# A change to a kernel

A Trainium2 kernel in raw Bass. Each change is traced through the code before it is run; then its result is given, and at the end why.

## The inputs

From the reference program:

~~~python
D_MODEL = 1024
BATCH = 1
SEQ = 256
DEPTH = 2
N_A_LAYERS = DEPTH // 2
N_B_LAYERS = DEPTH - N_A_LAYERS
D_FF = 4 * D_MODEL
NORM_EPS = 1e-6
RWKV_HEAD = 64
RWKV_HEADS = D_MODEL // RWKV_HEAD
D_DECAY_LORA = 64
D_AAA_LORA = 64
D_GATE_LORA = 160
GN_EPS = 64e-5
NSA_HEADS = 16
NSA_GROUPS = 4
NSA_HPG = NSA_HEADS // NSA_GROUPS
HEAD_DIM = 64
CMP_LEN = 32
CMP_STRIDE = 16
CMP_RATIO = CMP_LEN // CMP_STRIDE
SLC_LEN = 64
SLC_RATIO = SLC_LEN // CMP_STRIDE
TOP_N = 16
WINDOW = 512
PHI_HIDDEN = 128
Q_BLOCK = 64
N_KV_SLOTS = 6
FORCED_SCORE = 1e4
NEG_INF = -1e30
kernel_name = 'hybrid_rwkv7_nsa_yoco'
~~~

The reference program's inputs, by name, type and shape:

~~~text
x: float32 [1, 256, 1024]
c: float32 [1, 1024]
ada_w: float32 [2, 1024, 6144]
ada_b: float32 [2, 6144]
norm_g: float32 [2, 4, 1024]
mlp_up: float32 [2, 1024, 4096]
mlp_down: float32 [2, 4096, 1024]
rw_mu: float32 [1, 6, 1024]
rw_r: float32 [1, 1024, 1024]
rw_k: float32 [1, 1024, 1024]
rw_v: float32 [1, 1024, 1024]
rw_o: float32 [1, 1024, 1024]
rw_w0: float32 [1, 1024]
rw_wa: float32 [1, 1024, 64]
rw_wb: float32 [1, 64, 1024]
rw_a0: float32 [1, 1024]
rw_aa: float32 [1, 1024, 64]
rw_ab: float32 [1, 64, 1024]
rw_ga: float32 [1, 1024, 160]
rw_gb: float32 [1, 160, 1024]
rw_kk: float32 [1, 1024]
rw_ka: float32 [1, 1024]
rw_rk: float32 [1, 16, 64]
rw_lng: float32 [1, 1024]
rw_lnb: float32 [1, 1024]
kv_norm_g: float32 [1024]
kv_ada_w: float32 [1024, 2048]
kv_ada_b: float32 [2048]
kv_w: float32 [1024, 1536]
cmp_pos_k: float32 [32, 64]
cmp_pos_v: float32 [32, 64]
cmp_k_w1: float32 [2048, 128]
cmp_k_w2: float32 [128, 64]
cmp_v_w1: float32 [2048, 128]
cmp_v_w2: float32 [128, 64]
nsa_wqg: float32 [1, 1024, 1072]
nsa_wo: float32 [1, 1024, 1024]
~~~

## The kernel

This version passes the check below. Parts that the changes do not touch are left out, as marked.

~~~python
import numpy as np
import concourse.bass as bass
from concourse import mybir
from contextlib import ExitStack
F32 = mybir.dt.float32
F32R = mybir.dt.float32r
BF16 = mybir.dt.bfloat16
ALU = mybir.AluOpType
ACT = mybir.ActivationFunctionType
AX = mybir.AxisListType
P = 128
D = 1024
S = 256
DFF = 4096
KC = D // P
TB = S // P
H = 16
N = 64
NCH = S // N
G = 4
NCMP = 15
RING = 4
# ... lines 23 to 29 stand in the diff
        self.sem, self.n = sem, 0
    def next(self, k=1):
# ... lines 32 to 36 left out
    def do(self, ins):
        ins.then_inc(self.own.sem, 1)
        self.eng.wait_ge(self.own.sem, self.own.next())
    def tell(self, ins, tally):
        ins.then_inc(tally.sem, 1)
        self.eng.wait_ge(tally.sem, tally.next())
def scan_schedule():
    order = [(x, 0, h) for h in range(2) for x in ("prep", "turn")] + [("values", 0, 0), ("ada", 0, 0)]
    ada = 1
    per = ADA_PER_CHUNK
    for c in range(NCH):
# ... lines 48 to 52 left out
        for level in range(5):
            for x in "zp":
# ... lines 55 to 57 left out
                if x == "p":
                    for _ in range(2):
                        if ada < per * c + per:
                            order.append(("ada", ada, 0))
                            ada += 1
        assert not between
# ... lines 64 to 70 stand in the diff
    with ctx:
        base = 16512
        def at(name, shape, dt, kb):
            return nc.alloc_sbuf_tensor_at(name, shape, dt, offset=base + int(kb * KB))
        def sem(name):
            return ctx.enter_context(nc.semaphore(name))
# ... lines 77 to 79 left out
        R = 64
# ... lines 81 to 100 left out
        acc1 = at("acc1", [P, D], F32, R + 92)
# ... lines 102 to 116 left out
        acc = at("acc", [P, D], F32, 184.5)
        gt = [at(f"gt{i}", [P, D], F32, 188.5 + 4 * i) for i in range(2)]
# ... lines 119 to 121 left out
        ones = at("ones", [P, P], F32, C0 + .5)
# ... lines 123 to 127 left out
        pt1 = at("pt1", [P, 120], F32, C0 + 3.75)
        pt2 = at("pt2", [P, 112], F32, C0 + 4.25)
        pt3 = at("pt3", [P, 48], F32, C0 + 4.75)
        s16 = at("s16", [H, S], F32, C0 + 5)
        vec = at("vec", [P, 192], F32, C0 + 6)
        ps = ctx.enter_context(nc.psum_tensor("ps", [P, 8, 512], F32))
        def bank(b, n=1):
            return ps[:, b:b + n, :].rearrange("p b c -> p (b c)")
        MU = {n: 8 * i for i, n in enumerate("rwkvag")}
        W0, A0, KKC, KAC, RKC, LNG, LNB, KVG, CC = range(48, 120, 8)
        NG = 0
        KVB, POSK, POSV = 64, 80, 96
        names = ["gm", "sh", "omka", "cs", "neg", "gm2", "sh2", "gmkv", "shkv"]
        V = {n: vec[:, 8 * i:8 * i + 8] for i, n in enumerate(names)}
# ... lines 142 to 148 left out
        s_gate_bias = sem("gate_bias_loaded")
# ... lines 150 to 154 left out
        s_ada = sem("ada_piece_used")
        late_in = [sem(f"late_ada_loaded{i}") for i in range(LATE_RING)]
        s_late = sem("late_ada_piece_used")
# ... lines 158 to 162 left out
        s_cols_ps, s_cols = sem("ada_columns_psum"), sem("ada_columns")
# ... lines 164 to 169 left out
        s_kkraw, s_kksq, s_kkn_ps, s_kkstd, s_kkrs, s_kkb_ps, s_kkd = (
# ... lines 171 to 177 stand in the diff
        def w_piece(w, row, col):
            return ("W", w[row:row + 512, col:col + 512].rearrange("(k p) n -> p k n", p=P))
        def square(w):
            return [w_piece(w, 512 * kh, 512 * ch) for ch in range(2) for kh in range(2)]
# ... lines 182 to 191 stand in the diff
        def pair(name, shape, kb):
# ... lines 193 to 205 left out
        by_half = lambda name: [sem(f"{name}_{h}") for h in range(2)]
# ... lines 207 to 216 left out
        xr = at("xr", [P, TB, D], F32, R)
        xn = at("xn", [P, TB, D], F32, R + 8)
        ghi, glo = at("ghi", [P, KC, S], F32R, R + 16), at("glo", [P, KC, S], F32R, R + 24)
        hfull = at("hfull", [P, KC, S], F32, R + 32)
        sqF = at("sqF", [P, KC, S], F32, R + 8)
        zF = at("zF", [P, KC, S], F32, R + 40)
        nrow = [at("nrow0", [P, D], F32, R + 48), at("nrow1", [P, D], F32, R + 52)]
        pn = at("pn", [P, D], F32, R + 56)
        junk2 = at("junk2", [P, D], F32, R + 60)
        rs16 = at("rs16", [H, S], F32, R + 72)
        relu = at("relu", [P, 4, S], F32, R + 40)
# ... lines 228 to 245 stand in the diff
        pc = at("pc", [P, TB, H, 16], F32, R + 104)
# ... lines 247 to 268 left out
        n_mean_ps, n_cent, n_sq, n_var_ps, n_gstd, n_grstd, n_gb_ps, n_gn, n_aff, n_bb_ps, n_bv, n_z, n_zhi, n_zlo = (
# ... lines 270 to 272 left out
        n_nrow, n_gate_ps, n_gate = sem("norm_row_loaded"), sem("gate_psum"), sem("gate_ready")
# ... lines 274 to 280 stand in the diff
        n_wg, n_g_ps, n_gF, n_gt_ps, n_gates = (sem(n) for n in (
# ... lines 282 to 287 left out
        n_s_ps, n_nm, n_e, n_pr, n_pT_ps, n_pT, n_pcT, n_o_ps, n_o = (sem(n) for n in (
# ... lines 289 to 297 stand in the diff
        def place_feed_forward(layer):
            wu, wd = A["mlp_up"][layer], A["mlp_down"][layer]
            def up(g_):
                return [w_piece(wu, 512 * k, 512 * g_) for k in range(2)]
            def down(g_):
                return [w_piece(wd, 512 * g_, 512 * k) for k in range(2)]
            place(f"ff{layer}", up(0) + [x for g_ in range(1, 8) for x in up(g_) + down(g_ - 1)] + down(7))
        def up_at(layer, g_):
            return marks[f"ff{layer}"] + (4 * g_ - 2 if g_ else 0)
# ... lines 307 to 317 stand in the diff
        @block.sync
        def _(sp):
            col = lambda a: a.rearrange("(k p) -> k p", p=P)
            for n, at_row in (("c", CC), ("rw_w0", W0), ("rw_a0", A0), ("rw_kk", KKC)):
                sp.dma_start(rows1[at_row:at_row + 8, :], col(A[n][0])).then_inc(s_rows, 16)
            sp.dma_start(rows1[KVG:KVG + 8, :], col(A["kv_norm_g"])).then_inc(s_rows, 16)
            sp.dma_start(rows1[RKC:RKC + 8, :], A["rw_rk"][0].rearrange("(j e) n -> j (e n)", e=2)).then_inc(s_rows, 16)
            sp.dma_start(rows3[:, :], col(A["ada_b"][0])).then_inc(s_rows, 16)
            used = []
            w = a = 0
            for p, (kind, src) in enumerate(stream):
                if p >= RING:
                    k, n = used[p - RING]
                    if k == "A":
                        sp.wait_ge(s_ada, n + 1)
                    else:
                        sp.wait_ge(s_ws, n + 1)
# ... lines 335 to 337 left out
                used.append((kind, a if kind == "A" else w))
                if kind == "W" and w in LATE_AFTER:
# ... lines 340 to 345 stand in the diff
                      .then_inc(late_in[n % LATE_RING], 16)
                a, w = a + (kind == "A"), w + (kind == "W")
                if p == 7:
                    sp.dma_start(wa[:, :, :], A["rw_wa"][0].rearrange("(k p) n -> p k n", p=P)).then_inc(s_lora, 16)
                    sp.dma_start(aa[:, :, :], A["rw_aa"][0].rearrange("(k p) n -> p k n", p=P)).then_inc(s_lora, 16)
                    sp.dma_start(ga[:, :, :], A["rw_ga"][0].rearrange("(k p) n -> p k n", p=P)).then_inc(s_lora, 16)
                    sp.dma_start(wb[:, :], A["rw_wb"][0]).then_inc(s_lora, 16)
# ... lines 353 to 370 stand in the diff
            sp.wait_ge(n_out, 16 * TB)
        @block.gpsimd
        def _(pool):
            st = Steps(pool, c_pool)
            g = nc.gpsimd
            xlo_n = Tally(s_xlo)
# ... lines 377 to 384 stand in the diff
            st.do(g.memset(gnepsc, 64e-5))
            cst = Tally(s_const)
            st.tell(g.memset(ones[:, :], 1.0), cst)
# ... lines 388 to 413 left out
            pool.wait_ge(s_cols, 2)
# ... lines 415 to 442 left out
            pool.wait_ge(s_bk, NCH)
# ... lines 444 to 466 left out
            pool.wait_ge(s_y_ps, NCH)
            pool.wait_ge(s_bkt, 2 * NCH)
            pool.dma_start(xr[:, :, :], A["x"][0].rearrange("(b p) n -> p b n", p=P)).then_inc(n_xr, 16)
            def norm_row(dst, layer, which):
                pool.dma_start(dst[:, :], A["norm_g"][layer, which:which + 1, :].to_broadcast([P, D])).then_inc(n_nrow, 16)
            norm_row(nrow[0], 0, 1)
# ... lines 473 to 495 stand in the diff
                    if i == 0 or n % 2:
# ... lines 497 to 502 left out
            st.do(g.memset(kcmp[:, :, :, :], 0.0))
# ... lines 504 to 509 stand in the diff
            act.dma_start(rows1[0:48, :], A["rw_mu"][0].rearrange("i (k p) -> (i k) p", p=P)).then_inc(s_rows, 16)
            for n, at_row in (("rw_ka", KAC), ("rw_lng", LNG), ("rw_lnb", LNB)):
                act.dma_start(rows1[at_row:at_row + 8, :], col(A[n][0])).then_inc(s_rows, 16)
            act.dma_start(rows2[0:64, :], A["norm_g"].rearrange("l n (k p) -> (l n k) p", p=P)).then_inc(s_rows, 16)
            act.dma_start(rows2[KVB:KVB + 16, :], col(A["kv_ada_b"])).then_inc(s_rows, 16)
            act.dma_start(rows2[POSK:POSK + 16, :], A["cmp_pos_k"].rearrange("(a b) d -> a (b d)", b=2)).then_inc(s_rows, 16)
# ... lines 516 to 523 stand in the diff
                i = W_AT[q] % RING
                loaded(act, W_AT[q])
# ... lines 526 to 529 left out
            sc.activation(V["neg"], pt1[:, CC:CC + 8], ACT.Sigmoid).then_inc(s_sig_c, 1)
# ... lines 531 to 533 left out
            sc.activation(std, ss, ACT.Sqrt, scale=1.0 / D, bias=epsc).then_inc(s_ss, 1)
# ... lines 535 to 565 left out
            def projected(n, dst):
                act.wait_ge(s_ws, 2 * n + 2)
                sc.activation(dst, bank(2 * (n % 2), 2), ACT.Copy).then_inc(s_proj_ev, 1)
# ... lines 569 to 663 left out
            for h in range(2):
                act.wait_ge(n_gn, h + 1)
                for j in range(4 * h, 4 * h + 4):
                    ins = sc.activation(yF[:, j, :], yF[:, j, :], ACT.Identity, scale=pt1[:, LNG + j:LNG + j + 1],
                                        bias=pt1[:, LNB + j:LNB + j + 1])
# ... lines 669 to 731 left out
            kv0 = marks["kv"]
# ... lines 733 to 739 left out
            for br in range(2):
                weight_high(kv0 + 4 + 2 * br)
                act.wait_ge(s_ws, kv0 + 4 + 2 * br)
                b0 = 6 if br == 0 else 4
# ... lines 744 to 747 left out
                ins.then_inc(n_kv, 1)
# ... lines 749 to 751 left out
            q0 = marks["q"]
            act.wait_ge(n_g_ps, 1)
            sc.activation(gateF[:, :], ps[0:48, 0, 0:S], ACT.Sigmoid).then_inc(n_gF, 1)
            def q_half(n):
                act.wait_ge(s_ws, q0 + 2 * n + 2)
# ... lines 757 to 766 left out
            def exps(u):
# ... lines 768 to 772 left out
                for n in range(4):
                    src = bank(2 * (u % 2), tb + 1)[:, keys * n:keys * n + keys]
# ... lines 775 to 780 left out
            for u, (j, tb) in enumerate(UNITS):
# ... lines 782 to 784 left out
                if u >= 2:
                    act.wait_ge(n_o_ps, u - 1)
# ... lines 787 to 792 left out
            act.wait_ge(n_o, len(UNITS))
# ... lines 794 to 802 left out
        def _(v):
# ... lines 804 to 815 left out
            def ada_piece(a, dst, i, fresh):
                loaded(v, A_AT[a])
                for k in range(2):
                    src, c = raw[A_AT[a] % RING][:, D * k:D * k + D], V["cs"][:, 2 * i + k:2 * i + k + 1]
                    if fresh and i == 0 and k == 0:
                        ins = dv.tensor_scalar(dst[:, :], src, c, None, ALU.mult)
# ... lines 822 to 836 stand in the diff
                    v.wait_ge(s_ss, 1)
# ... lines 838 to 845 stand in the diff
                                       V["gm"][:, j:j + 1], V["sh"][:, j:j + 1], ALU.mult, ALU.add)
# ... lines 847 to 915 left out
            for c in range(NCH):
                for e in range(2):
                    rows, cols = slice(64 * e, 64 * e + 64), slice(N * c, N * c + N)
# ... lines 919 to 924 left out
            for what, c, h, *level in SCAN:
# ... lines 926 to 944 left out
                elif what == "p":
                    v.wait_ge(s_p_ps[h], 5 * c + level[0] + 1)
                    n = 2 if level[0] < 4 else 1
# ... lines 948 to 970 stand in the diff
                    st.do(dv.tensor_tensor(flat(wc), bank(6), flat(state), ALU.add))
                    if c:
                        v.wait_ge(s_state_sv, c)
                    st.tell(dv.tensor_tensor(state[:, :, :], wc[:, :, :],
                                             PL[:, c, :].unsqueeze(2).to_broadcast([P, KC, N]), ALU.mult), T["st"])
# ... lines 976 to 991 stand in the diff
            v.wait_ge(n_gb_ps, 1)
            for h in range(2):
                st.tell(dv.tensor_tensor(half(yF, h), half(yF, h), bank(4 + 2 * h, 2), ALU.mult), T["gn"])
# ... lines 995 to 1036 left out
            def feed_forward(layer):
                def hidden(g_):
                    u = g_ % 2
                    v.wait_ge(n_relu, 8 * layer + g_ + 1)
                    st.tell(dv.tensor_tensor(hid[:, :, :], relu[:, :, :], relu[:, :, :], ALU.mult), T["hfull"])
                    v.wait_ge(n_hhi, 8 * layer + g_ + 1)
                    st.tell(dv.tensor_tensor(hidlo[u][:, :, :], hid[:, :, :], hidhi[u][:, :, :].bitcast(F32), ALU.subtract),
                            T["hlo"])
# ... lines 1045 to 1052 stand in the diff
                                                      dst, ALU.mult, ALU.add)
                        st.tell(ins, T["late"]) if k else st.do(ins)
# ... lines 1055 to 1067 left out
            v.wait_ge(n_xr, 16)
# ... lines 1069 to 1092 stand in the diff
                    src = stk[:, i, :, :].rearrange("q g (n s) -> q s g n", s=16)[:, 0:16:2, :, h:h + NCMP]
# ... lines 1094 to 1105 left out
            st.do(dv.tensor_tensor(both(hx), both(hc), both(hc), ALU.mult))
# ... lines 1107 to 1113 stand in the diff
            v.wait_ge(n_hcT_ps, 1)
            st.tell(dv.tensor_copy(hcT[:, :, :], ps[:, 3, 0:P].rearrange("p (i n) -> p i n", i=2)[:, :, 0:60]), T["hcT"])
            def maxima(u):
                j, tb = UNITS[u]
                v.wait_ge(n_s_ps, u + 1)
                src = bank(2 * (u % 2), tb + 1).rearrange("p (n k) -> p n k", n=4)
# ... lines 1120 to 1124 left out
            for e in range(2):
# ... lines 1126 to 1131 stand in the diff
            v.wait_ge(n_masks, 2)
# ... lines 1133 to 1155 left out
            def o_copied(u):
                j, tb = UNITS[u]
                v.wait_ge(n_o_ps, u + 1)
                st.tell(dv.tensor_copy(oT[:, j, P * tb:P * tb + P], ps[:, 7, 0:P]), T["o"])
            for u, (j, tb) in enumerate(UNITS):
# ... lines 1161 to 1169 left out
                if u + 2 < len(UNITS):
                    maxima(u + 2)
            o_copied(len(UNITS) - 1)
# ... lines 1173 to 1181 stand in the diff
            mm = nc.tensor.matmul
# ... lines 1183 to 1188 left out
            for b in range(TB):
                pe.wait_ge(s_xhat, b + 1)
                for j in range(KC):
# ... lines 1192 to 1207 stand in the diff
                                                  (ga, xm3, P, 160, 7))):
# ... lines 1209 to 1232 left out
            def weights_by_x(q, m_out, hi, lo, k0, first, last):
                parts_ready(q)
                b = W_AT[q] % RING
                for m, out_ in enumerate(m_out):
                    for k in range(4):
                        cols = slice(P * m, P * m + P)
# ... lines 1239 to 1281 left out
            for what, c, h, *level in SCAN:
                par, js = c % 2, range(4 * h, 4 * h + 4)
                mine = [(j, e) for j in js for e in range(2)]
                if what == "prep":
                    if h == 0:
                        pe.wait_ge(s_bk, c + 1)
# ... lines 1288 to 1294 stand in the diff
                        rows, n = slice(64 * e, 64 * e + 64), j - 4 * h
# ... lines 1296 to 1303 left out
                elif what == "values":
                    pe.wait_ge(s_bkt, 2 * c + 2)
                    for j, e in heads:
                        rows = slice(64 * e, 64 * e + 64)
                        ins = mm(ps[64 - 64 * e:128 - 64 * e, 4, N * j:N * j + N], vF[rows, j, N * c:N * c + N], idc[rows, :],
# ... lines 1309 to 1317 stand in the diff
                        pe.wait_ge(s_zs[h], 5 * c)
# ... lines 1319 to 1380 left out
            def features(q, cols0, m_out, hi, lo, k0, first):
                b = W_AT[q] % RING
                for m, out_ in enumerate(m_out):
                    cols = slice(cols0 + P * m, cols0 + P * m + P)
# ... lines 1385 to 1391 left out
            def tokens(q, cols, outs, hi, lo, k0, first):
                b = W_AT[q] % RING
                for t, out_ in enumerate(outs):
                    rows = slice(P * t, P * t + P)
                    for k in range(4):
# ... lines 1397 to 1400 left out
                        ins = mm(out_, hi[:, k0 + k, rows], wlo[b][:, k, cols], start=False, stop=False,
                                 skip_group_check=True)
# ... lines 1403 to 1413 stand in the diff
            pe.wait_ge(s_zs[1], 5 * NCH)
            for j, out_ in enumerate(halves(0)):
# ... lines 1416 to 1432 stand in the diff
            def out_projection(q0, n_z_):
                for ch in range(2):
                    for kh in range(2):
                        q = q0 + 2 * ch + kh
                        parts_ready(q)
                        pe.wait_ge(n_zhi, n_z_ + kh + 1)
                        pe.wait_ge(n_zlo, n_z_ + kh + 1)
                        tokens(q, slice(0, 512), [ps[:, 2 * t + ch, :] for t in range(TB)], ghi, glo, 4 * kh,
                               lambda t: kh == 0).then_inc(s_ws, 1)
            out_projection(12, 0)
            norms = [0]
            def turned(b0):
                for b in range(TB):
                    norms[0] += 1
                    pe.wait_ge(n_xhat, norms[0])
                    for j in range(KC):
                        at_ = (j % 2) * S + P * b
                        ins = tr(ps[:, b0 + j // 2, at_:at_ + P], xn[:, b, P * j:P * j + P], ident[:, :])
                ins.then_inc(n_xT, 1)
            def h_ready(n, kh):
                pe.wait_ge(n_hi, 2 * n - 1 + kh)
                pe.wait_ge(n_lo, 2 * n - 1 + kh)
            def feed_forward(layer, n_h):
                def up(g_):
                    u, q = g_ % 2, up_at(layer, g_)
                    if 8 * layer + g_ > 1:
                        pe.wait_ge(n_relu, 8 * layer + g_ - 1)
                    outs = [ps[:, 4 + 2 * u + m // 2, (m % 2) * S:(m % 2) * S + S] for m in range(4)]
                    for kh in range(2):
# ... lines 1462 to 1464 left out
                        features(q + kh, 0, outs, ghi, glo, 4 * kh, kh == 0).then_inc(s_ws, 1)
                def down(g_):
                    u, q = g_ % 2, down_at(layer, g_)
                    pe.wait_ge(n_hhi, 8 * layer + g_ + 1)
                    pe.wait_ge(n_hlo, 8 * layer + g_ + 1)
# ... lines 1470 to 1473 left out
                pe.wait_ge(n_x, 4 * layer + 2)
                up(0)
# ... lines 1476 to 1493 stand in the diff
            for kh in range(2):
                h_ready(2, kh)
                parts_ready(kv0 + kh)
                features(kv0 + kh, 0, [ps[:, 4 + m // 2, (m % 2) * S:(m % 2) * S + S] for m in range(4)],
                         ghi, glo, 4 * kh, kh == 0).then_inc(s_ws, 1)
# ... lines 1499 to 1505 stand in the diff
                    q = kv0 + 2 + 2 * br + kh
                    parts_ready(q)
                    features(q, 0, [ps[:, b0, S * m:S * m + S] for m in range(2)], ghi, glo, 4 * kh, kh == 0)
                    tokens(q, slice(256, 512), [ps[:, b0 + 1, S * t:S * t + S] for t in range(TB)], ghi, glo, 4 * kh,
                           lambda t: kh == 0 and t == 0).then_inc(s_ws, 1)
# ... lines 1511 to 1516 left out
            def q_half(n):
                pe.wait_ge(n_kv, n + 1)
                pe.wait_ge(n_vt, n + 1)
                for kh in range(2):
                    q = q0 + 2 * n + kh
                    parts_ready(q)
                    features(q, 0, [ps[:, 6 - 2 * n + m // 2, (m % 2) * S:(m % 2) * S + S] for m in range(4)],
                             qhi, qlo, 4 * kh, kh == 0).then_inc(s_ws, 1)
# ... lines 1525 to 1548 left out
            pe.wait_ge(n_kdup, 32)
# ... lines 1550 to 1571 left out
            for u, (j, tb) in enumerate(UNITS):
# ... lines 1573 to 1590 left out
                for e in range(2):
                    out_ = ps[64 * e:64 * e + 64, 7, 0:P]
                    mm(out_, vcmp[:, j // 2, :], pcT[:, u % 2, e, :], start=True, stop=False)
                    for n, (e_, br, kb) in enumerate(blocks):
                        if e_ == e:
# ... lines 1596 to 1601 stand in the diff
def kernel(**inputs):
# ... lines 1603 to 1616 left out
~~~

## The check

Each version is built for the chip and then run in the instruction-level simulator with its race detector on. The run must end, and the outputs must be finite and agree with the reference within bounds. A version can fail by a data race, a semaphore race, a deadlock, NaN or inf, wrong values, a read of memory that it has not written, or a refusal by the build. The simulator fills memory that was never written with NaN and refuses most reads of bytes that still belong to an earlier tile. The race detector takes semaphore waits and drains, with what follows from them, as order. Queue order serves between TensorE's matmuls and transposes, except in the row-tile case below; on another engine it does not order a compute instruction's write after an earlier compute instruction's read, whatever the distance. It also counts as data races, when nothing orders them, two engines on one PSUM bank and 32-partition quadrant, reads included; two matmuls from different row tiles of one tiling mode into one bank and quadrant; and two Pool instructions in which different Q7 cores both read or both write the same 16 partitions, the cores being counted from each operand's start partition. A wait on an engine's compute instruction covers its earlier compute instructions. Most reads of SBUF or PSUM bytes last written under another tensor's name are refused, padding included.

## Change 1, to the kernel above

~~~diff
--- before.py
+++ after.py
@@ -23,7 +23,7 @@
 DECAY = float(np.exp(-0.5))
 NEG = -1e30
 KB = 1024
-ADA_PER_CHUNK = 6
+ADA_PER_CHUNK = 3
 LATE_RING = 3
 class Tally:
     def __init__(self, sem):
@@ -64,7 +64,8 @@
         while ada < per * c + per:
             order.append(("ada", ada, 0))
             ada += 1
-        order.append(("cols", c, 2 * min(c + 2, NCH)))
+        if c in (1, 2):
+            order.append(("cols", c - 1, 2 * min(c + 2, NCH)))
     return order + [(x, NCH - 1, 0) for x in "wuy"]
 def hybrid_kernel(nc, A, out):
     ctx = ExitStack()
@@ -171,7 +172,7 @@
             sem(n) for n in ("kk_scaled", "kk_squared", "kk_norm_psum", "kk_norm", "kk_rnorm",
                              "kk_rnorm_spread_psum", "kk_normed"))
         s_kaf, s_prk, s_bonus_ps, s_bonus = sem("k_factor"), sem("r_k_product"), sem("bonus_psum"), sem("bonus")
-        s_bk0, s_bk, s_kr = sem("bk_zeroed"), sem("bk_ready"), sem("kr_ready")
+        s_bk, s_kr = sem("bk_ready"), sem("kr_ready")
         def ada_pieces(w, part):
             return [("A", w[256 * i:256 * i + 256, D * part:D * part + D]
                      .rearrange("(k p) n -> p k n", p=P)) for i in range(4)]
@@ -182,10 +183,10 @@
         ada0, ada1 = A["ada_w"][0], A["ada_w"][1]
         start_pieces = ada_pieces(ada0, 0) + ada_pieces(ada0, 1)
         proj_pieces = square(A["rw_k"][0]) + square(A["rw_r"][0]) + square(A["rw_v"][0])
-        columns = [ada_pieces(ada0, 3), ada_pieces(ada0, 4), ada_pieces(A["kv_ada_w"], 0), ada_pieces(A["kv_ada_w"], 1)]
-        gate_pieces = ada_pieces(ada0, 2) + ada_pieces(ada0, 5)
-        scan_pieces = [x for c in range(NCH) for x in columns[c] + gate_pieces[2 * c:2 * c + 2]] + square(A["rw_o"][0])
-        late_pieces = [x for part in range(6) for x in ada_pieces(ada1, part)]
+        scan_pieces = ada_pieces(ada0, 3) + ada_pieces(ada0, 4) + ada_pieces(ada0, 2) + square(A["rw_o"][0])
+        late_parts = [(ada0, A["ada_b"][0], 5), (A["kv_ada_w"], A["kv_ada_b"], 0), (A["kv_ada_w"], A["kv_ada_b"], 1),
+                      (ada1, A["ada_b"][1], 0), (ada1, A["ada_b"][1], 1), (ada1, A["ada_b"][1], 5)]
+        late_pieces = [x for w, _, part in late_parts for x in ada_pieces(w, part)]
         stream = start_pieces + proj_pieces + scan_pieces
         W_AT = [p for p, x in enumerate(stream) if x[0] == "W"]
         A_AT = [p for p, x in enumerate(stream) if x[0] == "A"]
@@ -228,18 +229,20 @@
         hid = at("hid", [P, 4, S], F32, R + 44)
         hidhi = [at(f"hidhi{i}", [P, 4, S], F32R, R + 48 + 4 * i) for i in range(2)]
         hidlo = [at(f"hidlo{i}", [P, 4, S], F32R, R + 56 + 4 * i) for i in range(2)]
-        acc6 = at("acc6", [P, 6 * D], F32, R + 64)
+        acc5 = at("acc5", [P, 5 * D], F32, R + 64)
+        acc_g = at("accg", [P, D], F32, R + 84)
+        acc_b = [at("accb0", [P, D], F32, R + 72), at("accb1", [P, D], F32, 192.5), at("accb2", [P, D], F32, R + 76)]
         late = [at(f"late{i}", [P, 2048], F32, R + 96 + 8 * i) for i in range(LATE_RING)]
         qT = at("qT", [P, KC, S], F32, R + 40)
         kall = at("kall", [P, G, 2, 2, S], F32, R + 48)
         vtok = at("vtok", [P, TB, 2, S], F32, R + 64)
         kcF = at("kcF", [P, 2, 2, S], F32, R + 68)
         stk = at("stk", [P, 2, G, S], F32, R + 76)
-        nrow_b = [at("nrow2", [P, D], F32, R + 88), at("nrow3", [P, D], F32, R + 92)]
+        nrow_b = [at("nrow2", [P, D], F32, R + 92), at("nrow3", [P, D], F32, R + 88)]
         xcmp = at("xcmp", [P, 2, 16, 64], F32, R + 88)
         w1 = [at(f"cmpw1{i}", [P, 16, P], F32, R + 96 + 8 * i) for i in range(2)]
         qhi, qlo = at("qhi", [P, KC, S], F32R, R + 8), at("qlo", [P, KC, S], F32R, R + 112)
-        gB = [at("gateB0", [P, D], F32, R + 72), at("gateB1", [P, D], F32, 192.5)]
+        gB = [at("gateB0", [P, D], F32, R + 80), at("gateB1", [P, D], F32, 192.5)]
         prob = [at(f"prob{i}", [P, 2, 2, S], F32, R + 16 + 4 * i) for i in range(2)]
         probT = [at(f"probT{i}", [P, 8, P], F32, R + 24 + 4 * i) for i in range(2)]
         oT = at("oT", [P, KC, S], F32, R + 96)
@@ -274,7 +277,7 @@
         n_xr, n_ss, n_rstd, n_x = sem("residual_loaded"), sem("row_norm"), sem("row_rnorm"), sem("residual_added")
         n_xhat, n_xT, n_full, n_hi, n_lo = (sem(n) for n in ("row_normed", "x_turned", "h_full", "h_high", "h_low"))
         n_relu, n_hhi, n_hfull, n_hlo = sem("relu_done"), sem("hidden_high"), sem("hidden_full"), sem("hidden_low")
-        n_acc6 = sem("ada_sums_begun")
+        n_acc5 = sem("ada_bias_row_loaded")
         n_out = sem("result_stored")
         n_kall0, n_kv, n_vt, n_kdup, n_kc, n_stk, n_qT = (sem(n) for n in (
             "keys_zeroed", "keys_copied", "values_copied_tok", "keys_doubled", "compress_input", "compress_stacked", "q_copied"))
@@ -289,9 +292,10 @@
             "scores", "score_max", "exps", "probs", "probs_turned", "probs_copied", "cmp_probs_copied", "o_psum", "o_copied"))
         UNITS = [(j, tb) for j in range(KC) for tb in range(TB)]
         GELU = float(np.sqrt(2 / np.pi))
-        marks = {}
+        marks, ada_marks = {}, {}
         def place(name, pieces):
             marks[name] = len(W_AT)
+            ada_marks[name] = len(A_AT)
             for piece in pieces:
                 (W_AT if piece[0] == "W" else A_AT).append(len(stream))
                 stream.append(piece)
@@ -307,11 +311,14 @@
         def down_at(layer, g_):
             return marks[f"ff{layer}"] + (4 * g_ + 4 if g_ < 7 else 30)
         place_feed_forward(0)
-        place("kv", [w_piece(A["kv_w"], 512 * kh, 512 * b) for b in range(3) for kh in range(2)])
-        place("q", [w_piece(A["nsa_wqg"][0], 512 * kh, 512 * ch) for ch in range(2) for kh in range(2)])
+        kv_pieces = [w_piece(A["kv_w"], 512 * kh, 512 * b) for b in range(3) for kh in range(2)]
+        mid_pieces = [x for part in (2, 3, 4) for x in ada_pieces(ada1, part)]
+        place("kv", kv_pieces[:2] + [x for n in range(4) for x in (kv_pieces[2 + n], mid_pieces[n])])
+        place("q", [x for n in range(4) for x in (square(A["nsa_wqg"][0])[n], mid_pieces[4 + n])] + mid_pieces[8:])
         place("wo", square(A["nsa_wo"][0]))
         place_feed_forward(1)
-        LATE_AFTER = {marks["ff0"] + 2 + a: a for a in range(24)}
+        LATE_AFTER = {marks["ff0"] + 2 + a: a for a in range(20)}
+        LATE_AFTER.update({marks["ff1"] + 4 + 2 * a: 20 + a for a in range(4)})
         block = ctx.enter_context(nc.Block())
         def loaded(eng, p):
             eng.wait_ge(raw_in[p % RING], 16 * (p // RING + 1))
@@ -340,6 +347,8 @@
                     n = LATE_AFTER[w]
                     if n == 0:
                         sp.wait_ge(n_z, 2)
+                    if n == 20:
+                        sp.wait_ge(n_zlo, 4)
                     if n >= LATE_RING:
                         sp.wait_ge(s_late, n - LATE_RING + 1)
                     sp.dma_start(late[n % LATE_RING][:, :].rearrange("p (k n) -> p k n", k=2), late_pieces[n][1])\
@@ -353,18 +362,6 @@
                     sp.dma_start(ab[:, :], A["rw_ab"][0]).then_inc(s_lora, 16)
                     sp.dma_start(gb0[:, :], A["rw_gb"][0, 0:P, :]).then_inc(s_lora, 16)
                     sp.dma_start(gb1[:, :], A["rw_gb"][0, P:160, :]).then_inc(s_lora, 16)
-                if p == W_AT[marks["wo"]] - 1:
-                    sp.wait_ge(n_kc, 1)
-                    sp.wait_ge(n_gate, 4)
-                    for i in range(2):
-                        for e in range(2):
-                            for odd in range(2):
-                                sp.dma_start(stk[64 * odd:64 * odd + 64, i, e::2, 0:S - odd],
-                                             kcF[64 * e:64 * e + 64, i, :, odd:S]).then_inc(n_stk, 16)
-                    sp.wait_ge(n_kv, 2)
-                    for e in range(2):
-                        sp.dma_start(kall[64 - 64 * e:128 - 64 * e, e::2, 1 - e, :, :],
-                                     kall[64 * e:64 * e + 64, e::2, e, :, :]).then_inc(n_kdup, 16)
             for b in range(TB):
                 sp.wait_ge(n_x, 7 + b)
                 sp.dma_start(out[0, P * b:P * b + P, :], xr[:, b, :]).then_inc(n_out, 16)
@@ -377,8 +374,7 @@
             def select(view, base, pattern, by, op=ALU.is_ge, fill=0.0):
                 st.do(g.affine_select(out=view, in_=view, compare_op=op, fill=fill, base=base,
                                       pattern=pattern, channel_multiplier=by))
-            for i in range(2):
-                st.do(g.memset(gt[i][:, :], 0.0))
+            st.do(g.memset(gt[0][:, :], 0.0))
             st.do(g.memset(ident[:, :], 0.0))
             select(ident[:, :], 0, [[-1, P]], 1, ALU.not_equal, 1.0)
             st.do(g.memset(epsc, 1e-6))
@@ -473,23 +469,34 @@
             norm_row(nrow[1], 0, 3)
             pool.wait_ge(n_grstd, 1)
             pool.wait_ge(n_gb_ps, 1)
-            st.do(g.memset(acc6[:, :], 0.0))
-            pool.dma_start(acc6[0:1, :], A["ada_b"][1:2, :]).then_inc(n_acc6, 16)
-            pool.wait_ge(n_bv, 1)
-            for l, which in ((0, 1), (1, 3)):
-                norm_row(nrow_b[l], 1, which)
+            st.do(g.memset(acc5[:, :], 0.0))
+            for n, (_, bias, part) in enumerate(late_parts[0:5]):
+                pool.dma_start(acc5[0:1, D * n:D * n + D], bias[D * part:D * part + D].unsqueeze(0)).then_inc(n_acc5, 16)
             pool.wait_ge(n_x, 4)
             pool.wait_ge(n_xhat, 4)
             kall0, mk = Tally(n_kall0), Tally(n_masks)
             for e in range(2):
                 i = g.memset(kall[64 * e:64 * e + 64, :, 1 - e, :, :], 0.0)
                 st.tell(i, kall0) if e else st.do(i)
+            for n in range(3):
+                st.do(g.memset(acc_b[n][:, :], 0.0))
+                pool.dma_start(acc_b[n][0:1, :], A["ada_b"][1:2, D * (2 + n):D * (3 + n)]).then_inc(n_acc5, 16)
             pool.dma_start(wg[:, :, :], A["nsa_wqg"][0, :, D:D + 48].rearrange("(k p) n -> p k n", p=P)).then_inc(n_wg, 16)
             for i, (a, b) in enumerate((("cmp_k_w1", "cmp_k_w2"), ("cmp_v_w1", "cmp_v_w2"))):
                 pool.dma_start(w1[i][:, :, :], A[a].rearrange("(p r) n -> r p n", r=P)).then_inc(n_w1, 16)
                 for n in range(2 - i):
                     dst = w2[1][:, :] if i else w2[0][:, n, :]
                     pool.dma_start(dst, A[b][:, :]).then_inc(n_w1, 16)
+            pool.wait_ge(n_kc, 1)
+            for i in range(2):
+                for e in range(2):
+                    for odd in range(2):
+                        pool.dma_start(stk[64 * odd:64 * odd + 64, i, e::2, 0:S - odd],
+                                       kcF[64 * e:64 * e + 64, i, :, odd:S]).then_inc(n_stk, 16)
+            pool.wait_ge(n_kv, 2)
+            for e in range(2):
+                pool.dma_start(kall[64 - 64 * e:128 - 64 * e, e::2, 1 - e, :, :],
+                               kall[64 * e:64 * e + 64, e::2, e, :, :]).then_inc(n_kdup, 16)
             st.do(g.memset(causal[:, :, :, :], 0.0))
             for i in range(2):
                 for n in range(4):
@@ -504,6 +511,11 @@
             st.tell(g.memset(vcmp[:, :, :], 0.0), mk)
             pool.wait_ge(n_hc_ps, 1)
             st.tell(g.memset(pcT[:, :, :, :], 0.0), mk)
+            for l, which in ((0, 1), (1, 3)):
+                norm_row(nrow_b[l], 1, which)
+            pool.wait_ge(n_o_ps, len(UNITS))
+            st.do(g.memset(acc_g[:, :], 0.0))
+            pool.dma_start(acc_g[0:1, :], A["ada_b"][1:2, 5 * D:6 * D]).then_inc(n_acc5, 16)
         @block.scalar
         def _(act):
             col = lambda a: a.rearrange("(k p) -> k p", p=P)
@@ -516,8 +528,7 @@
             act.dma_start(rows2[POSV:POSV + 16, :], A["cmp_pos_v"].rearrange("(a b) d -> a (b d)", b=2)).then_inc(s_rows, 16)
             act.dma_start(xt[:, :, :], A["x"][0].rearrange("(b p) n -> p b n", p=P)).then_inc(s_x, 16)
             act.wait_ge(s_const, 1)
-            for i, part in enumerate((2, 5)):
-                act.dma_start(gt[i][0:1, :], A["ada_b"][0:1, D * part:D * part + D]).then_inc(s_gate_bias, 16)
+            act.dma_start(gt[0][0:1, :], A["ada_b"][0:1, 2 * D:3 * D]).then_inc(s_gate_bias, 16)
             st = Steps(act, c_act)
             sc = nc.scalar
             def weight_high(q):
@@ -822,15 +833,21 @@
                     else:
                         ins = dv.scalar_tensor_tensor(dst[:, :], src, c, dst[:, :], ALU.mult, ALU.add)
                     st.tell(ins, T["ada"]) if k else st.do(ins)
-            def column(b0):
-                return bank(b0, 2).rearrange("p (k n) -> p k n", k=KC)[:, :, 0]
-            def shift_cols(b0, n, bias, dst):
-                v.wait_ge(s_cols_ps, n)
-                st.tell(dv.tensor_tensor(dst, column(b0), bias, ALU.add), T["cols"])
-            def scale_cols(b0, n, bias, norm, dst):
-                v.wait_ge(s_cols_ps, n)
-                st.do(dv.tensor_tensor(dst, column(b0), bias, ALU.add))
+            def column(b, n):
+                return ps[:, b, 256 + 8 * n:264 + 8 * n]
+            def shift_cols(src, bias, dst):
+                v.wait_ge(s_cols_ps, T["cols"].n + 1)
+                st.tell(dv.tensor_tensor(dst, src, bias, ALU.add), T["cols"])
+            def scale_cols(src, bias, norm, dst):
+                v.wait_ge(s_cols_ps, T["cols"].n + 1)
+                st.do(dv.tensor_tensor(dst, src, bias, ALU.add))
                 st.tell(dv.scalar_tensor_tensor(dst, dst, 1.0, norm, ALU.add, ALU.mult), T["cols"])
+            def biased_cols(src, norm, dst, last):
+                v.wait_ge(s_cols_ps, last)
+                if norm is None:
+                    st.tell(dv.tensor_copy(dst, src), T["cols"])
+                else:
+                    st.tell(dv.scalar_tensor_tensor(dst, src, 1.0, norm, ALU.add, ALU.mult), T["cols"])
             for i in range(4):
                 ada_piece(i, acc, i, True)
                 if i == 2:
@@ -838,8 +855,8 @@
                     st.tell(dv.reciprocal(rstd, std), T["rstd"])
             for i in range(4):
                 ada_piece(4 + i, acc1, i, True)
-            shift_cols(6, 1, pt3[:, 0:8], V["sh"])
-            scale_cols(4, 2, pt3[:, 8:16], pt2[:, 0:8], V["gm"])
+            shift_cols(column(6, 0), pt3[:, 0:8], V["sh"])
+            scale_cols(column(4, 0), pt3[:, 8:16], pt2[:, 0:8], V["gm"])
             v.wait_ge(s_xT, 1)
             for j in range(KC):
                 ins = dv.tensor_scalar(hF[:, j, :], ps[:, j // 2, (j % 2) * S:(j % 2) * S + S],
@@ -948,23 +965,17 @@
                     cur = tt[par][:, h, 0:n, :, :].rearrange("p a j t -> p (a j t)")
                     st.tell(dv.tensor_tensor(cur, cur, bank(2 + h)[:, 0:256 * n], ALU.add), ttt[h])
                 elif what == "ada":
-                    n, i = divmod(c, ADA_PER_CHUNK)
-                    if i < 4:
-                        if n and i == 0:
-                            v.wait_ge(s_cols_ps, 2 + n)
-                        ada_piece(8 + c, acc, i, True)
+                    if c < 8:
+                        ada_piece(8 + c, gt[1] if c >= 4 else acc, c % 4, True)
                     else:
-                        if c == 4:
-                            v.wait_ge(s_gate_bias, 32)
-                        ada_piece(8 + c, gt[n // 2], 2 * (n % 2) + i - 4, False)
+                        if c == 8:
+                            v.wait_ge(s_gate_bias, 16)
+                        ada_piece(8 + c, gt[0], c % 4, False)
                 elif what == "cols":
-                    bias, dst, norm = ((pt3[:, 24:32], "sh2", None), (pt3[:, 32:40], "gm2", pt2[:, 16:24]),
-                                       (pt2[:, KVB:KVB + 8], "shkv", None),
-                                       (pt2[:, KVB + 8:KVB + 16], "gmkv", pt1[:, KVG:KVG + 8]))[c]
-                    if norm is None:
-                        shift_cols(4, 3 + c, bias, V[dst])
+                    if c == 0:
+                        shift_cols(column(4, 0), pt3[:, 24:32], V["sh2"])
                     else:
-                        scale_cols(4, 3 + c, bias, norm, V[dst])
+                        scale_cols(column(4, 0), pt3[:, 32:40], pt2[:, 16:24], V["gm2"])
                 elif what == "s":
                     v.wait_ge(s_st_ps, c + 1)
                     flat = lambda t: t[:, :, :].rearrange("p j t -> p (j t)")
@@ -976,16 +987,15 @@
             T.update({n: Tally(s) for n, s in dict(cent=n_cent, grstd=n_grstd, gn=n_gn, bv=n_bv, z=n_z, zlo=n_zlo, late=s_late,
                       gate=n_gate, nrstd=n_rstd, x=n_x, full=n_full, lo=n_lo, hfull=n_hfull, hlo=n_hlo).items()})
             flat = lambda t: t[:, :, :].rearrange("p j t -> p (j t)")
-            def gate_row(n, dst, norm):
-                v.wait_ge(n_gate_ps, n)
-                st.tell(dv.tensor_tensor(dst[:, :], bank(6, 2), norm[:, :], ALU.mult), T["gate"])
+            def gate_row(b0, dst, norm):
+                v.wait_ge(n_gate_ps, T["gate"].n + 1)
+                st.tell(dv.tensor_tensor(dst[:, :], bank(b0, 2), norm[:, :], ALU.mult), T["gate"])
             v.wait_ge(n_mean_ps, 1)
             st.tell(dv.scalar_tensor_tensor(flat(yF), bank(0, 4), -1.0 / N, flat(yF), ALU.mult, ALU.add), T["cent"])
             v.wait_ge(n_nrow, 32)
-            gate_row(1, gt[0], nrow[0])
+            gate_row(6, gt[0], nrow[0])
             v.wait_ge(n_gstd, 1)
             st.tell(dv.reciprocal(rs16[:, :], rs16[:, :]), T["grstd"])
-            gate_row(2, gt[1], nrow[1])
             v.wait_ge(n_bb_ps, 1)
             st.tell(dv.tensor_tensor(flat(sqF), bank(0, 4), flat(vF), ALU.mult), T["bv"])
             half = lambda t, h: t[:, 4 * h:4 * h + 4, :].rearrange("p j t -> p (j t)")
@@ -1045,8 +1055,10 @@
                 def ada_late(a):
                     v.wait_ge(late_in[a % LATE_RING], 16 * (a // LATE_RING + 1))
                     if a == 0:
-                        v.wait_ge(n_acc6, 16)
-                    dst = acc6[:, D * (a // 4):D * (a // 4) + D]
+                        v.wait_ge(n_acc5, 16 * 5)
+                    if a == 20:
+                        v.wait_ge(n_acc5, 16 * 9)
+                    dst = acc5[:, D * (a // 4):D * (a // 4) + D] if a < 20 else acc_g[:, :]
                     for k in range(2):
                         n = 2 * (a % 4) + k
                         ins = dv.scalar_tensor_tensor(dst, late[a % LATE_RING][:, D * k:D * k + D], V["cs"][:, n:n + 1],
@@ -1069,24 +1081,23 @@
             post_norm(gt[0])
             pre_norm(4, "gm2", "sh2", ghi, glo, 16)
             feed_forward(0)
+            gate_row(4, gt[1], nrow[1])
+            for n, (name, norm) in enumerate((("shkv", None), ("gmkv", pt1[:, KVG:KVG + 8]), ("shB1", None),
+                                              ("gmB1", pt2[:, 32:40]))):
+                biased_cols(column(6, n), norm, V[name], 8)
             post_norm(gt[1])
             T.update({n: Tally(s_) for n, s_ in dict(gates=n_gates, xcmp=n_xcmp, hx=n_hx, hc=n_hc, hcT=n_hcT, c=n_c, scx=n_scx,
                       pc=n_pc, nm=n_nm, pr=n_pr, o=n_o).items()})
-            for n, (name, norm) in enumerate((("shB1", None), ("gmB1", 32), ("shB2", None), ("gmB2", 48))):
-                v.wait_ge(s_cols_ps, 7 + n)
-                src = column(4 + 2 * (n % 2))
-                if norm is None:
-                    st.tell(dv.tensor_copy(V[name], src), T["cols"])
-                else:
-                    st.tell(dv.scalar_tensor_tensor(V[name], src, 1.0, pt2[:, norm:norm + 8], ALU.add, ALU.mult), T["cols"])
-            v.wait_ge(n_nrow, 64)
-            gate_row(3, gB[0], nrow_b[0])
-            gate_row(4, gB[1], nrow_b[1])
             kv0, q0 = marks["kv"], marks["q"]
             pre_norm(0, "gmkv", "shkv", ghi, glo, kv0)
             modulated(0, "gmB1", "shB1", qhi, qlo)
-            for q in range(kv0 + 2, q0 + 2):
+            def mid_piece(n):
+                if n == 0:
+                    v.wait_ge(n_acc5, 16 * 8)
+                ada_piece(ada_marks["kv"] + n, acc_b[n // 4], n % 4, False)
+            for n, q in enumerate(range(kv0 + 2, q0 + 2)):
                 weight_low(q)
+                mid_piece(n)
             v.wait_ge(n_stk, 16 * 8)
             for i, pos in enumerate((POSK, POSV)):
                 for h in range(2):
@@ -1107,7 +1118,9 @@
             st.do(dv.tensor_scalar(both(hx), both(hx), 0.044715, 1.0, ALU.mult, ALU.add))
             st.tell(dv.tensor_tensor(both(hx), both(hx), both(hc), ALU.mult), T["hx"])
             weight_low(q0 + 2)
+            mid_piece(6)
             weight_low(q0 + 3)
+            mid_piece(7)
             v.wait_ge(n_tanh, 1)
             st.do(dv.scalar_tensor_tensor(both(hc), both(hx), 1.0, both(hc), ALU.add, ALU.mult))
             st.tell(dv.tensor_scalar(both(hc), both(hc), 0.5, None, ALU.mult), T["hc"])
@@ -1126,6 +1139,8 @@
                 rows = slice(64 * e, 64 * e + 64)
                 st.do(dv.tensor_copy(kcmp[rows, :, e, 0:NCMP], ps[rows, 2, 0:60].rearrange("p (g n) -> p g n", g=G)))
             st.tell(dv.tensor_copy(vcmp[0:NCMP, :, :].rearrange("p g d -> p (g d)"), ps[0:NCMP, 2, 64:64 + G * 64]), T["c"])
+            for n in range(8, 12):
+                mid_piece(n)
             weight_low(q0 + 4)
             weight_low(q0 + 5)
             v.wait_ge(n_sc_ps, 1)
@@ -1173,9 +1188,14 @@
             split_z(oT, 2)
             weight_low(q0 + 6)
             weight_low(q0 + 7)
+            v.wait_ge(n_nrow, 64)
+            gate_row(4, gB[0], nrow_b[0])
+            biased_cols(column(6, 0), None, V["shB2"], 10)
+            biased_cols(column(6, 1), pt2[:, 48:56], V["gmB2"], 10)
             post_norm(gB[0])
             pre_norm(4, "gmB2", "shB2", ghi, glo, q0 + 8)
             feed_forward(1)
+            gate_row(4, gB[1], nrow_b[1])
             post_norm(gB[1])
         @block.tensor
         def _(pe):
@@ -1192,16 +1212,16 @@
                     at_ = (j % 2) * S + P * b
                     ins = tr(ps[:, j // 2, at_:at_ + P], xt[:, b, P * j:P * j + P], ident[:, :])
             ins.then_inc(s_xT, 1)
-            def ada_columns(src, b0):
+            def ada_columns(src, b, n):
                 for j in range(KC):
-                    ins = mm(ps[:, b0 + j // 4, P * (j % 4):P * (j % 4) + P], src[:, P * j:P * j + P], ones[:, :],
-                             start=True, stop=True)
+                    at_ = 256 + 8 * n + j
+                    ins = mm(ps[:, b, at_:at_ + 1], src[:, P * j:P * j + P], ones[:, 0:1], start=True, stop=True)
                 ins.then_inc(s_cols_ps, 1)
             pe.wait_ge(s_pt, 2)
             pe.wait_ge(s_ada, 4)
-            ada_columns(acc, 6)
+            ada_columns(acc, 6, 0)
             pe.wait_ge(s_ada, 8)
-            ada_columns(acc1, 4)
+            ada_columns(acc1, 4, 0)
             pe.wait_ge(s_lora, 16 * 7)
             pe.wait_ge(s_cols, 2)
             for i, (w, x, m0, m1, b) in enumerate(((wa, xm, 0, 64, 4), (aa, xm2, 0, 64, 5), (ga, xm3, 0, P, 6),
@@ -1288,7 +1308,8 @@
                         pe.wait_ge(s_kr, 1)
                         if c:
                             pe.wait_ge(s_v, c)
-                            pe.wait_ge(s_cols, 1 + c)
+                            if c == 3:
+                                pe.wait_ge(s_cols, 3)
                     else:
                         pe.wait_ge(s_bkt, 2 * c + 1)
                     for j, e in mine:
@@ -1309,9 +1330,9 @@
                                  start=True, stop=True)
                     ins.then_inc(s_v_ps, 1)
                 elif what == "cols":
-                    pe.wait_ge(s_ada, 8 + ADA_PER_CHUNK * c + 4)
+                    pe.wait_ge(s_ada, 12 + 4 * c)
                     pe.wait_ge(s_v, h // 2)
-                    ada_columns(acc, 4)
+                    ada_columns(gt[1] if c else acc, 4, 0)
                 elif what == "start":
                     pe.wait_ge(s_tt0[h], c + 1)
                     if c:
@@ -1403,11 +1424,9 @@
                 return ins
             def halves(b0):
                 return [ps[:, b0 + j // 2, (j % 2) * S:(j % 2) * S + S] for j in range(KC)]
-            def gate_row(src, wait):
-                if wait:
-                    pe.wait_ge(n_gate, wait)
+            def gate_row(src, b0):
                 for n in range(2):
-                    ins = mm(ps[:, 6 + n, :], ones[:, :], src[:, 512 * n:512 * n + 512], start=True, stop=True)
+                    ins = mm(ps[:, b0 + n, :], ones[:, :], src[:, 512 * n:512 * n + 512], start=True, stop=True)
                 ins.then_inc(n_gate_ps, 1)
             pe.wait_ge(s_y, NCH)
             pe.wait_ge(s_zs[0], 5 * NCH)
@@ -1416,17 +1435,16 @@
                 ins = mm(out_, bones[:, :], yF[:, j, :], start=True, stop=True)
             ins.then_inc(n_mean_ps, 1)
             pe.wait_ge(s_ada, 8 + ADA_PER_CHUNK * NCH)
-            gate_row(gt[0], 0)
+            gate_row(gt[0], 6)
             pe.wait_ge(n_sq, 1)
             for j in range(KC):
                 ins = mm(ps[0:H, 4, 0:S], ind[:, j, :], sqF[:, j, :], start=(j == 0), stop=(j == KC - 1))
             ins.then_inc(n_var_ps, 1)
-            gate_row(gt[1], 1)
             for j, out_ in enumerate(halves(0)):
                 ins = mm(out_, indt[:, P * j:P * j + P], s16[:, :], start=True, stop=True)
             ins.then_inc(n_bb_ps, 1)
             pe.wait_ge(n_grstd, 1)
-            pe.wait_ge(n_gate, 2)
+            pe.wait_ge(n_gate, 1)
             for j, out_ in enumerate(halves(4)):
                 ins = mm(out_, indt[:, P * j:P * j + P], rs16[:, :], start=True, stop=True)
             ins.then_inc(n_gb_ps, 1)
@@ -1476,18 +1494,16 @@
                 for g_ in range(1, 8):
                     up(g_)
                     down(g_ - 1)
+                pe.wait_ge(n_relu, 8 * layer + 7)
+                pe.wait_ge(s_late, 24 if layer else 20)
+                gate_row(acc_g[:, :] if layer else acc5[:, 0:D], 4)
+                if layer == 0:
+                    pe.wait_ge(n_relu, 8)
+                    for n in range(4):
+                        ada_columns(acc5[:, D * (n + 1):D * (n + 2)], 6, n)
                 down(7)
             turned(4)
             feed_forward(0, 1)
-            pe.wait_ge(s_late, 24)
-            pe.wait_ge(n_relu, 8)
-            for n, part in enumerate((0, 1, 3, 4)):
-                if n >= 2:
-                    pe.wait_ge(s_cols, 5 + n)
-                ada_columns(acc6[:, D * part:D * part + D], 4 + 2 * (n % 2))
-            pe.wait_ge(s_cols, 10)
-            gate_row(acc6[:, 2 * D:3 * D], 0)
-            gate_row(acc6[:, 5 * D:6 * D], 3)
             pe.wait_ge(n_x, 4)
             turned(0)
             kv0, q0 = marks["kv"], marks["q"]
@@ -1499,7 +1515,7 @@
             for br in range(2):
                 b0 = 6 - 2 * br
                 if br == 0:
-                    pe.wait_ge(n_gate, 4)
+                    pe.wait_ge(s_cols, 8)
                 else:
                     pe.wait_ge(n_kc, 1)
                 for kh in range(2):
@@ -1596,6 +1612,9 @@
                             ins = mm(out_, vtok[:, kb, br, 64 * (j // 2):64 * (j // 2) + 64], probT[u % 2][:, n, :],
                                      start=False, stop=(br == 1 and kb == tb))
                 ins.then_inc(n_o_ps, 1)
+            gate_row(acc_b[0], 4)
+            ada_columns(acc_b[1], 6, 0)
+            ada_columns(acc_b[2], 6, 1)
             out_projection(q0 + 4, 2)
             turned(4)
             feed_forward(1, 4)
~~~

### Trace

1. Hunks in order.
- `ADA_PER_CHUNK` goes from 6 to 3. "cols" stays only for c = 1, 2, renumbered 0 and 1.
- `s_bk0` is dropped.
- The stream is reshuffled: `scan_pieces` holds 12 A pieces, and `late_parts` has six parts.
- Buffers: `acc6` becomes `acc5` (R+64) and `acc_g` (R+84). `acc_b` is added at R+72, 192.5 and R+76. `nrow_b` swaps places, and `gB[0]` moves to R+80.
- `n_acc6` becomes `n_acc5`.
- `ada_marks` is added, and `mid_pieces` are woven into "kv" and "q". `LATE_AFTER` holds 20 entries plus 4 in ff1.
- SP gains a wait on `n_zlo`. Its stk and kall DMAs move to Pool.
- Pool: one gt memset goes. Bias rows go to `acc5`, `acc_b` and `acc_g`. The norm rows move late.
- ACT: one gate bias DMA.
- DVE: column helpers, gate rows and `mid_piece` calls.
- PE: one-column `ada_columns`, `gate_row(src, b0)`, and gate and column products inside `feed_forward`.

2. Schedule counts. 4 chunks × 3 = 12 scan pieces, matching parts 3, 4 and 2 at four each. "cols" 0 comes at the end of chunk 1, when ada has reached 6, and PE waits `s_ada >= 12`, that is 8 + 4. "cols" 1 comes at the end of chunk 2 (ada 9) and waits 16, that is 8 + 8. `gate_row(gt[0], 6)` waits 8 + 12 = 20. All three are attainable.

3. Does dropping the memset of `gt[1]` leave a read of unwritten bytes? Pieces 4 to 7 go to `gt[1]` with fresh True, and the i = 0, k = 0 form is `tensor_scalar(dst, src, c, None, ALU.mult)`, which writes without reading dst. `gt[0]` is still memset, its row 0 comes from the ACT DMA, and c == 8 waits `s_gate_bias` 16. Closed.

4. Bank 4 around "cols". PE waits `s_v` 3 for cols 0 and 4 for cols 1, so the value copies have left the bank. The next prep, chunk 3, waits `s_cols` 3, that is 2 start columns + 1. After cols 1, the next printed use of bank 4 is the variance product behind `n_sq`. DVE writes `cent` after its column read, so an ACT square that depends on `cent` comes after that read. The ACT lines are left out, but nothing printed contradicts this.

5. Gate and column products at the end of `feed_forward`. `gate_row(..., 4)` writes banks 4 and 5 after `n_relu >= 8*layer+7`. Groups 0, 2, 4 and 6 use those banks, and group 6 is the seventh relu. The columns go to bank 6 after `n_relu` 8, which covers group 7. Columns 256 to 287 of bank 6 hold four sets of 8, each with start=True and no accumulation, so clearing bits does no harm. DVE reads them after `s_cols_ps` 8: start 2, scan 2, ff0 4. PE waits `s_cols >= 8` before kv reuses bank 6. Closed.

6. Late pieces. `n_acc5` reaches 80 from the five `acc5` rows, 128 with the three `acc_b` rows, and 144 with `acc_g`. DVE waits 80, 128 and 144. Each is the whole sum issued so far, so no partial count can satisfy it. The lines calling `ada_late` are left out, so their trip counts are not judged.

7. `acc_b` bytes before their memset. Pool waits `n_x` 4 and `n_xhat` 4. `acc_b[1]` shares 192.5 with `gt[1]`, whose last reader is `post_norm(gt[1])`, which produces `n_x` 4. `acc_b[0]` (R+72..R+76) and `acc_b[2]` (R+76..R+80) lie on old `acc5`, read by PE before down(7). Their start is ordered.

8. Does anything else occupy those bytes until `out_projection`? `vtok` is 2·2·256·4 = 4 KiB, R+64..R+68. `kcF` is 4 KiB, R+68..R+72. `acc_b[0]` is clear at R+72..R+76. `stk` is `[P, 2, G, S]`: 2·4·256·4 = 8192 bytes, R+76..R+84. `acc_b[2]` is 4096 bytes, R+76..R+80. So `acc_b[2]` lies exactly on `stk[:, 0, :, :]`.

9. Are the two uses disjoint in time? Pool order is: memset of `acc_b[2]` (n = 2), then `pool.dma_start(acc_b[n][0:1, :], ...).then_inc(n_acc5, 16)`, then wg and w1 DMAs, then `pool.wait_ge(n_kc, 1)`, then `pool.dma_start(stk[64 * odd:64 * odd + 64, i, e::2, 0:S - odd], ...)`. With i = 0, odd = 0, e = 0 this writes partitions 0 to 63, groups 0 and 2, columns 0 to 255, so partition 0 at R+76..R+77 and R+78..R+79. The bias DMA wrote partition 0 over R+76..R+80. These are two writes to the same bytes.

10. What orders them? Both are DMAs from Pool. The Trainium skill's DMA page says descriptors on one engine's queue start in order but may finish their writes out of order, nothing orders DMAs across the 16 engines, and only a completion semaphore orders a pair. Pool never waits on `n_acc5`. The name is new, so its only waits are the printed DVE ones.

11. Could `n_kc` imply the bias landed? ACT raises it for the compress input, produced by kv0 and kv0+1. The DVE wait for 128 stands in `mid_piece(0)`, after `weight_low(kv0 + 2)`. PE does kv0 and kv0+1 from parts made by `pre_norm(..., kv0)`, without that wait. In the stream, piece kv0+3 reuses the slot of kv0 and does not need the first mid piece consumed. PE itself waits `n_kc` only before kv0+4. The ACT lines raising `n_kc` are left out, but none of them can wait on `n_acc5`. The pair is unordered.

12. The sequel, if the race were ignored. DVE waits `n_stk` 128, reads `stk`, then runs `mid_piece(8)` to `mid_piece(11)` after the `vcmp` copy. Those accumulate into `acc_b[2]` with fresh False, reading bytes last written under `stk`. The memset and bias are gone, so that read would be refused, or `gmB2` would be wrong. It is certain but later.

13. Remaining places. `nrow_b` on R+88..R+96 overlaps `xcmp` (8 KiB at R+88), and it loads after `n_hc_ps`, once the compress products are done. `gB[0]` at R+80 overlaps stk's second half, long dead. Late pieces 20 to 23 overlap `oT`, and piece 20 waits `n_zlo` 4, after the split of `oT`. Moving the stk and kall DMAs to Pool keeps their `n_kc` and `n_kv` waits. No cycle appears here, since Pool's earlier steps do not depend on later pieces.

14. Weighing. The first fault met is the bias row DMA into `acc_b[2]` against the stk DMA onto the same bytes, with no semaphore between them. It is unordered on any schedule, and for these two writes the detector counts only waits and drains, with what follows from them. The stale-name read at `mid_piece(8)` comes later and ranks second, with wrong values third. The forecast is a data race.

Verdict before the run: it fails with a data race (chance of passing: 4 in 100).

### Result

The version read memory that it had not written, or went out of bounds.

~~~text
RuntimeError: Attempt to read data for sbuf tensor nrow1_143 (id: 100) accessed memory that's potentially conflicting with
  - hidhi1_150 (line 75, 
~~~

## Trying a fix

The message says a read of `nrow1` touches bytes that conflict with `hidhi1`; it is cut after `(line 75,`. `nrow1` and `hidhi1` both take R + 52 to R + 56. Change 1 moved the read of `nrow[1]` to `gate_row(4, gt[1], nrow[1])` after `feed_forward(0)`, whose odd groups have written `hidhi[1]`. Old `gate_row(2, ...)` read it before them. The row needs 4 KiB untouched until that read. R + 88 is vacant since `nrow_b` loads late, but requires the dropped `n_bv` wait, so the `n_nrow` wait must be split, or DVE blocks before `n_bv`. Steps 8 to 12 add a fault: `acc_b[2]` is prepared under `stk`; its memset and bias must follow `n_hc_ps`.

~~~diff
--- before.py
+++ after.py
@@ -222,5 +222,5 @@
         sqF = at("sqF", [P, KC, S], F32, R + 8)
         zF = at("zF", [P, KC, S], F32, R + 40)
-        nrow = [at("nrow0", [P, D], F32, R + 48), at("nrow1", [P, D], F32, R + 52)]
+        nrow = [at("nrow0", [P, D], F32, R + 48), at("nrow1", [P, D], F32, R + 88)]
         pn = at("pn", [P, D], F32, R + 56)
         junk2 = at("junk2", [P, D], F32, R + 60)
@@ -467,5 +467,4 @@
                 pool.dma_start(dst[:, :], A["norm_g"][layer, which:which + 1, :].to_broadcast([P, D])).then_inc(n_nrow, 16)
             norm_row(nrow[0], 0, 1)
-            norm_row(nrow[1], 0, 3)
             pool.wait_ge(n_grstd, 1)
             pool.wait_ge(n_gb_ps, 1)
@@ -473,4 +472,6 @@
             for n, (_, bias, part) in enumerate(late_parts[0:5]):
                 pool.dma_start(acc5[0:1, D * n:D * n + D], bias[D * part:D * part + D].unsqueeze(0)).then_inc(n_acc5, 16)
+            pool.wait_ge(n_bv, 1)
+            norm_row(nrow[1], 0, 3)
             pool.wait_ge(n_x, 4)
             pool.wait_ge(n_xhat, 4)
@@ -479,5 +480,5 @@
                 i = g.memset(kall[64 * e:64 * e + 64, :, 1 - e, :, :], 0.0)
                 st.tell(i, kall0) if e else st.do(i)
-            for n in range(3):
+            for n in range(2):
                 st.do(g.memset(acc_b[n][:, :], 0.0))
                 pool.dma_start(acc_b[n][0:1, :], A["ada_b"][1:2, D * (2 + n):D * (3 + n)]).then_inc(n_acc5, 16)
@@ -512,4 +513,6 @@
             pool.wait_ge(n_hc_ps, 1)
             st.tell(g.memset(pcT[:, :, :, :], 0.0), mk)
+            st.do(g.memset(acc_b[2][:, :], 0.0))
+            pool.dma_start(acc_b[2][0:1, :], A["ada_b"][1:2, 4 * D:5 * D]).then_inc(n_acc5, 16)
             for l, which in ((0, 1), (1, 3)):
                 norm_row(nrow_b[l], 1, which)
@@ -993,5 +996,5 @@
             v.wait_ge(n_mean_ps, 1)
             st.tell(dv.scalar_tensor_tensor(flat(yF), bank(0, 4), -1.0 / N, flat(yF), ALU.mult, ALU.add), T["cent"])
-            v.wait_ge(n_nrow, 32)
+            v.wait_ge(n_nrow, 16)
             gate_row(6, gt[0], nrow[0])
             v.wait_ge(n_gstd, 1)
@@ -1082,4 +1085,5 @@
             pre_norm(4, "gm2", "sh2", ghi, glo, 16)
             feed_forward(0)
+            v.wait_ge(n_nrow, 32)
             gate_row(4, gt[1], nrow[1])
             for n, (name, norm) in enumerate((("shkv", None), ("gmkv", pt1[:, KVG:KVG + 8]), ("shB1", None),
@@ -1094,4 +1098,6 @@
             def mid_piece(n):
                 if n == 0:
+                    v.wait_ge(n_acc5, 16 * 7)
+                if n == 8:
                     v.wait_ge(n_acc5, 16 * 8)
                 ada_piece(ada_marks["kv"] + n, acc_b[n // 4], n % 4, False)
~~~

R + 88 to R + 92 lies outside every printed buffer of `feed_forward(0)`, and `xcmp` is written only after the gate product. Counts 16 and 32 on `n_nrow`, and 112, 128 and 144 on `n_acc5`, each come before the next load is issued. The `n_hc_ps` wait likely puts `acc_b[2]` behind every read of `stk`; that rests on left-out lines. A hidden tensor on R + 72 to R + 76 or R + 84, or a bank order after the scan, could still fail it. Chance of passing: 66 in 100.

The patched version passed the check.

The run shows the version with both repairs passing; it tests neither alone, and no chip run was made. `acc_b[2]` still shares its bytes with `stk`, but the two are now used one after the other. The patch cures them, but Pool prepares `acc_b[2]` later and again waits for `n_bv`. "must follow `n_hc_ps`" is too strong: by the printed buffers R + 84, where `stk` ends, would serve if `acc_g` moved off it. That `n_hc_ps` covers every read of `stk` was a guess at left-out lines, and so was the need for the `n_bv` wait before a load to R + 88.

## Why change 1 failed

The check refuses most reads of bytes last written under another tensor's name. Before the change, the early gate product protected the row. For the second fault, two DMA writes to the same bytes need a completion wait between them, and the later sums would read bytes written under `stk`. By the code a chip would multiply the gate by hidden activations in place of the norm gain (not run).

The trace in hindsight. Step 5 went wrong. It followed the PE side of `gate_row(..., 4)` and its banks, and closed without asking what the DVE call reads. Step 1 mentions only "gate rows", so the move of the call across `feed_forward(0)` was never checked against the bytes of its norm row.

Steps 8 to 12 found a second fault, which the recount supports. It was not met in the first run, because the refused read of the norm row stopped that run earlier. The patched version does not have it, since the memset and the bias of `acc_b[2]` now come after `n_hc_ps`. Step 14 therefore ranked a later fault first.

Step 13 also misplaces the late pieces. With `late[n % LATE_RING]` at `R + 96 + 8 * i`, only piece 21 lies on `oT` (R+96..R+104), while pieces 20 and 23 go to R+112 and piece 22 to R+104. The `n_zlo` wait before piece 20 still covers piece 21.

To carry over. When a read moves later past a block, list every operand of that read, and compare its byte range with each buffer the block writes, besides checking banks and semaphores.
